# A change to a kernel

A Trainium2 kernel in raw Bass. Each change is traced through the code before it is run; then its result is given, and at the end why.

## The inputs

From the reference program:

~~~python
D_MODEL = 1024
BATCH = 1
SEQ = 256
DEPTH = 2
CTX_LEN = 256
GRID_W = 64
N_EVEN = (DEPTH + 1) // 2
N_ODD = DEPTH // 2
EPS = 1e-6
MLA_HEADS = 8
QK_NOPE = 64
QK_ROPE = 32
QK_HEAD = QK_NOPE + QK_ROPE
V_HEAD = 64
Q_LORA = 384
KV_LORA = 256
ROPE_BASE = 10000.0
Q_BLOCK = 128
FNET_GROUPS = 4
FNET_GROUP_W = 128
FNET_W = FNET_GROUPS * FNET_GROUP_W
CONF_GROUPS = 4
CONF_W = 512
CONF_WIDTH = 31
SC_W = 512
SC_WIDTH = 3
D_FF = -(-8 * D_MODEL // (3 * 256)) * 256
EVEN_KV_END = Q_LORA + KV_LORA + QK_ROPE
EVEN_IN = EVEN_KV_END + FNET_W
EVEN_MIX = MLA_HEADS * V_HEAD + FNET_W
ODD_IN = 2 * CONF_W + 3 * SC_W
ODD_MIX = CONF_W + SC_W
DEPTH_2 = 1
N_MIXERS = 2
N_MOD = 6
NORM_EPS = 1e-6
NA_HEADS = 16
NA_HEAD_DIM = D_MODEL // NA_HEADS
NA_WIN_H = 8
NA_WIN_W = 16
HY_FILTER_WIDTH = 64
HY_EMB_DIM = 33
HY_BANDS = (HY_EMB_DIM - 1) // 2
HY_SHORT_WIDTH = 3
HY_DECAY_TARGET = 1e-2
HY_SHORT_DECAY_PCT = 0.3
HY_LONG_DECAY_PCT = 1.5
D_FF_2 = 2816
FFN_CONV_WIDTH = 3
def setup_inputs(seed=0):
    out = dict(first_inputs(seed))
    for name, value in second_inputs(seed + 1).items():
        if name != "x":
            out[name + "_2"] = value
    return out
def setup_inputs(seed=0):
    import zlib
    import numpy as np
    out = dict(_drawn_inputs(seed))
    spreads = {}
    factors = {'ctx': 4.611,
     'a_q_ln_g': 8.0,
     'a_kv_ln_g': 8.0,
     'a_w_uq': 2.678,
     'a_w_uk': 2.957,
     'a_q_norm_g': 8.0,
     'a_k_norm_g': 8.0,
     'b_conf_dw_b': 8.0,
     'b_conf_ln_g': 7.388,
     'b_conf_ln_b': 8.0,
     'l0_norm1_2': 8.0,
     'l0_na_q_gain_2': 8.0,
     'l0_na_k_gain_2': 8.0,
     'l0_na_rpb_2': 8.0,
     'l0_ffn_conv_b_2': 31.669,
     'l0_norm2_2': 8.0}
    for name, (base, spread) in spreads.items():
        noise = np.random.default_rng([zlib.crc32(name.encode()), seed]).standard_normal(out[name].shape)
        drawn = base * np.exp(spread * noise) if base else spread * noise
        out[name] = jnp.asarray(drawn.astype(out[name].dtype))
    for name, factor in factors.items():
        out[name] = (out[name] * factor).astype(out[name].dtype)
    return out
~~~

## The kernel

This version passes the check below. Parts that the changes do not touch are left out, as marked.

~~~python
import math
from contextlib import ExitStack
import numpy as np
import concourse.bass as bass
from concourse import mybir
P = 128
D = 1024
KT = D // P
T = 256
F_FF = 2816
FT = F_FF // P
EPS = 1e-6
LAYERS = 3
MODS = 6 * KT
MLA_H, NOPE, ROPE_D, QK, VH = 8, 64, 32, 96, 64
QL_T, KVL_T, FN_T = 3, 2, 4
CONF_K, SC_K, CG = 31, 3, 4
NA_H, NA_D, GRID_W, WIN = 16, 64, 64, 16
ROWS = T // GRID_W
# ... lines 20 to 22 left out
BLK = KT * P
RING = 6
AGRP = 4
# ... lines 26 to 45 left out
N_A = LAYERS * MODS
# ... lines 47 to 84 left out
    out, at = {}, 0
    for name, n in sizes:
        out[name] = (at, at + n)
        at += n
    return out, at
PARAMS, N_PARAMS = columns([
    ("c", LAYERS * KT * 2), ("ada_b", LAYERS * MODS), ("norm1", LAYERS * KT), ("norm2", LAYERS * KT),
    ("q_ln", QL_T), ("kv_ln", KVL_T), ("q_norm", 1), ("k_norm", 1), ("k_nope", 1),
    ("conf_dw", CG * CONF_K), ("conf_b", CG), ("ln_g", CG), ("ln_b", CG), ("sc_dw", CG * SC_K),
    ("na_q", 1), ("na_k", 1), ("ff_conv", FT * 4)])
N_SELECT = 142
CONSTS, N_CONSTS = columns([
    ("ident", P), ("ones", 1), ("of_pair", 2), ("of_rope", MLA_H), ("of_query", 1), ("of_cond", 2), ("cos", T),
    ("sin", T), ("dft_c", 2 * P), ("dft_n", 2 * 2 * T), ("mask", GRID_W)])
# ... lines 99 to 106 stand in the diff
    t = np.zeros((P, N_CONSTS), np.float32)
    def put(name, a):
        c0, _ = CONSTS[name]
        t[:a.shape[0], c0:c0 + a.shape[1]] = a
    put("ident", np.eye(P))
    put("ones", np.ones((P, 1)))
    row = np.arange(P)[:, None]
    put("of_pair", (row // NA_D == np.arange(2)).astype(np.float32))
    put("of_rope", np.repeat((row >= NOPE) & (row < QK), MLA_H, axis=1).astype(np.float32))
    put("of_query", (row < QK).astype(np.float32))
    put("of_cond", (row % 32 == np.arange(2)).astype(np.float32))
    per_axis = ROPE_D // 4
    inv = np.float32(10000.0) ** (-np.arange(per_axis, dtype=np.float32) / np.float32(per_axis))
    n = np.arange(T)
# ... lines 121 to 131 left out
    norm = 1.0 / math.sqrt(T * P)
    both = np.stack([np.cos(w) * norm, -np.sin(w) * norm])
# ... lines 134 to 139 left out
def program(nc, weights, ada, xt_in, ctx1_in, ctx2_in, params_in, consts_in, rpb_in, out_t):
# ... lines 141 to 144 left out
    with ctx:
# ... lines 146 to 185 left out
        bank = [ctx.enter_context(nc.psum_tensor(f"bank{i}", [P, 2 * T], fp)) for i in range(8)]
# ... lines 187 to 240 left out
        cond_copied = sem("cond_row_copied")
# ... lines 242 to 267 left out
        def place_tile(name, b, taken, made=None):
            if made is None:
                made_count[b] += 1
                made = (full[b], made_count[b])
            tiles[name] = (b, made, last_taken[b])
            last_taken[b] = taken
        def used(w):
            return (w_used, w + 1)
        def place_stat(name, b):
            place_tile(("sum", name), b, (root_ready, STAT_ORDER.index(name) + 1))
        def place_norm(n):
            place_stat(("norm", n), 7)
            place_tile(("inv", n), 4 if n == 1 else 5, (tmp_ready, KT * (n + 1)))
        def place_rows(g):
            n = row_place(g)
            place_tile(("rows", g), 2 if n in (1, 3) else 6, (ada_copied, n + 1), (a_used, AGRP * (n + 1)))
            place_tile(("columns", g), (3, 4)[n % 2] if n < 4 else 6, (mod_ready, n + 1), (ada_turned, n + 1))
        def place_cond(n, b0):
            for half in range(2):
                place_tile(("cond", n, half), b0 + half, (cond_copied, 2 * n + half + 1))
        for g in ROW_GROUPS[:4]:
            place_rows(g)
        place_norm(0)
        place_norm(1)
        place_cond(0, 0)
        for j in range(N_IN0):
            place_tile(("in0", j), j % 4, (kr_taken, 1) if j == 9 else (lat_ready, j + 1), used(W_IN0 + j))
        place_stat("ql", 5)
        place_tile(("inv", "ql"), 6, (ltmp_ready, QL_T))
        place_stat("kv", 7)
        place_tile(("inv", "kv"), 4, (ltmp_ready, QL_T + KVL_T))
        for g in range(FN_T):
            place_tile(("dft1", g), (2, 3, 0, 5)[g], (f1_ready, g + 1))
        for g in range(FN_T):
            place_tile(("dft2", g), 2 + g % 2, (o_lo, g + 1))
        for u in range(8):
            place_tile(("pj", u), u % 2, (unit_ready, u + 1), None if u < 7 else used(W_UK))
        place_stat("mq", 5)
        place_stat("mk", 7)
        for t in range(4):
            place_tile(("v0", t), t, (v_ready, t + 1), None if t < 3 else used(W_UV))
        for h in range(MLA_H):
            place_tile(("inv", "mk", h), 4 + h % 2, (head_ready, h + 1))
# ... lines 311 to 314 left out
        def place_attention(name, heads, at0, o0):
            for n in range(2 * heads):
                place_tile((name, "sc", n), (7, 0, 1, 6)[n % 4], (exp_ready, at0 + n + 1))
                place_tile((name, "tr", n), 2 + n % 2, turned_by(name, at0, n))
            for p in range(heads // 2):
                place_tile((name, "o", p), 4 + p % 2, (o_normed, at0 // 4 + p + 1))
        def place_ffn(layer):
            if layer == 0:
                place_stat(("norm", 5), 4)
# ... lines 324 to 326 left out
            for j in range(KT):
                place_tile(("out", layer, j), j % 4, (x_updated, 2 * KT * layer + j + 1),
# ... lines 329 to 331 left out
                place_rows((24, 27)[layer])
            if layer == 1:
                place_tile(("inv", 5), 6, (tmp_ready, KT * 6))
            for b in range(4):
                place_tile(("acc", layer, b), b, (x_updated, KT * (2 * layer + 1) + 2 * b + 2),
                           used((W_FF0, W_FF1, W_FF2)[layer] + 3 * FT - 1))
            for s in range(2):
                place_tile(("up", layer, s), 4 + s, (ff_mul, FT * (layer + 1) + s + 1), used(-1))
        place_attention("mla", MLA_H, 0, 4)
        place_ffn(0)
        place_norm(3)
        place_rows(25)
        for j in range(N_IN1):
            g = j // 2
            taken = ((sc_out, j - 15) if j >= 16 else (conf_ready, g + 1) if j % 2
                     else (sg_ready, g + 1) if j < 8 else (scc_ready, g - 3))
            place_tile(("in1", j), j % 4, taken, used(W_IN1 + j))
        place_cond(1, 4)
        for half in range(2):
            place_tile(("csum", half), 4, (cen_ready, half + 1))
            place_stat(("conf", half), 5)
            place_tile(("inv", "conf", half), 5, (cn_ready, half + 1))
        place_ffn(1)
        place_norm(6)
        for j in range(16):
            place_tile(("qk", j), j % 3, (unit_ready, 8 + j + 1), used(W_K2 + j))
            place_stat(("qk", j), 3 + 4 * (j % 2))
            place_tile(("inv", "qk", j), 4 + j % 2, (head_ready, MLA_H + j + 1))
        for half in range(2):
            for t in range(4):
                place_tile(("v2", half, t), ((6, 1, 2, 0), (3, 4, 5, 2))[half][t], (v_ready, 4 + 4 * half + t + 1),
                           used(W_V2 + 4 * half + 3) if t == 3 else None)
        place_attention("na", NA_H, 16, 16)
        place_ffn(2)
        for s in range(2):
            place_tile(("gate", s), 6 + s, (ff_pad, FT), used(-1))
# ... lines 368 to 397 left out
        def _(sp):
            def load_w(w, s):
                if w - RING in WHOLE:
                    sp.wait_ge(w_used, w - RING + 1)
                elif w >= RING:
# ... lines 403 to 405 left out
            def ada_to(n):
                while ada_next[0] < n:
# ... lines 408 to 411 left out
                    else:
# ... lines 413 to 416 left out
                        elif old >= 0:
# ... lines 418 to 442 left out
        def _(pool):
# ... lines 444 to 451 left out
            def add_squares(n):
                v = sq_of(n)
                for k in range(1, POOLED[n]):
                    pool.wait_ge(*squared(n, k))
                    nc.gpsimd.tensor_tensor(v[:, 0, :], v[:, 0, :], v[:, k, :], ADD).then_inc(added, 1)
                    pooled[0] += 1
                    if k + 1 < POOLED[n]:
                        pool.wait_ge(added, pooled[0])
            def mask_bias(h):
                pool.wait_ge(b_loaded[h % BIAS_HOMES], 16 * (h // BIAS_HOMES + 1))
                nc.gpsimd.tensor_tensor(bias_of(h), bias_of(h), cc("mask").unsqueeze(2).broadcast_to([P, GRID_W, DRS]),
                                        ADD).then_inc(bias_ready, 1)
            pooled = [0]
            add_squares(0)
            add_squares(1)
            pool.wait_ge(rope_ready, 1)
# ... lines 468 to 475 stand in the diff
                    continue
                pool.wait_ge(taps_made, m + 1)
                if k > 1:
                    pool.wait_ge(pool_taps, added_to(m - 1))
                first = tap[:, (m - 1) % TAP_RING, :] if k == 1 else cacc[:, g, :]
                nc.gpsimd.tensor_tensor(cacc[:, g, :], first, tap[:, m % TAP_RING, :], ADD).then_inc(pool_taps, 1)
                if k == POOL_K - 1:
                    pool.wait_ge(pool_taps, added_to(m))
                    pool.wait_ge(base_ready, POOL_CONV.index(g) + 1)
                    nc.gpsimd.tensor_tensor(cacc[:, g, :], cacc[:, g, :], ccen[:, g, :], ADD).then_inc(pool_taps, 1)
            add_squares(4)
            add_squares(6)
            pool.wait_ge(s_tab, 16)
            pool.wait_ge(ada_summed, AGRP * sums_before(24))
# ... lines 490 to 502 left out
            add_squares(7)
        @block.scalar
        def _(act):
# ... lines 506 to 515 left out
                    if n not in WHOLE:
                        split_hi(n, n % RING, n // RING + 1)
                    hi_next[0] += 1
            def warm(func):
                act.wait_ge(const_ready, 2)
                nc.scalar.activation(warmed[:], eps[:], func).then_inc(act_seq, 1)
                steps[0] += 1
                act.wait_ge(act_seq, steps[0])
            def root(name, width, bias=eps):
                b = wait_tile(act, ("sum", name))
                c0, c1 = STATS[name]
                nc.scalar.activation(stat[:, c0:c1], b[:, 0:c1 - c0], ACT.Sqrt, bias=bias[:], scale=1.0 / width)\
                    .then_inc(root_ready, 1)
            def ada_copy(g):
                b = wait_tile(act, ("rows", g))
                if row_place(g):
                    act.wait_ge(ada_turned, row_place(g))
                nc.scalar.copy(ada_s[:], b[:, :]).then_inc(ada_copied, 1)
            def cond_copy(n):
                for half in range(2):
                    b = wait_tile(act, ("cond", n, half))
                    nc.scalar.copy(cond_row[n][:, half * 512:(half + 1) * 512], b[:, :]).then_inc(cond_copied, 1)
            def square(n, k):
                src, upd = NORMS[n][0], UPDATES[n]
                if k == 0 and n < 2:
                    act.wait_ge((s_x, s_ctx)[n], 16)
                if k == 0 and n == 5:
                    act.wait_ge(s_ctx, 32)
                if src == "x" and upd:
                    act.wait_ge(x_updated, KT * (upd - 1) + k + 1)
                v = ctxT if src == "c" else xT
                nc.scalar.activation(sq_of(n)[:, k, :], v[:, k, :], ACT.Square)\
                    .then_inc(ctx_sq if n == 5 else sq_ready, 1)
            def norm_root(n):
                act.wait_ge(const_ready, 2)
                root(("norm", n), D)
            def shift(n, k):
                _, c0, col, layer, which = NORMS[n]
                act.wait_ge(tmp_ready, KT * n + k + 1)
                sh = mods[:, layer, 3 * KT * which + k, col:col + 1]
                nc.scalar.activation(h_hi[:, k, c0:c0 + T], tmp[:, k, :], ACT.Identity, bias=sh).then_inc(hhi_ready, 1)
            def norm(n):
                for k in range(KT):
                    shift(n, k)
            def project_out(w0, n):
                for j in range(KT):
                    split_to(w0 + max(j + LEAD, 5))
                    if j:
                        square(n, j - 1)
                    if j in (1, 2, 3, 4) and n == 2:
                        square(5, 2 * j - 2)
# ... lines 567 to 575 stand in the diff
                act.wait_ge(nmax_ready, at0 + n + 1)
                if n >= PROBS:
                    act.wait_ge(full_of((name, "tr", n - PROBS)), tiles[name, "tr", n - PROBS][1][1])
                nc.scalar.activation(prob[:, n % PROBS, :], b[:, :], ACT.Exp, bias=nmax[:, n:n + 1],
                                     scale=query_scale(n), accum_out=rsum[:, n:n + 1]).then_inc(exp_ready, 1)
            def attention(name, heads, at0, o0, query_scale, w_next, begun=0):
                def turned(n):
                    if name == "na" and n % 4 == 3:
                        return
                    b = wait_tile(act, (name, "tr", n))
                    j, e = n // 2, n % 2
                    if j >= 2:
                        act.wait_ge(pv_done, at0 + 2 * (j - 1))
                    nc.scalar.copy(probT[:, j % 2, e, :, :], b[:, :].rearrange("p (k q) -> p k q", k=4))\
# ... lines 590 to 649 left out
                    high(0)
                    hi(7, splits_on)
                    activate(1)
                    if layer == 2:
                        gelu(1)
                    high(1)
                    hi(8, splits_on and more)
                    hi(9, splits_on and more)
                warm(ACT.Silu if layer < 2 else ACT.Gelu)
                for i in range(FT // 2 - (layer == 2)):
                    turn(i, more=layer or i < FT // 2 - 1)
                if layer == 2:
                    turn(FT // 2 - 1, splits_on=False)
                hi_next[0] = w0 + 3 * FT + (LEAD if layer else 2)
# ... lines 664 to 670 stand in the diff
            warm(ACT.Sqrt)
            ada_copy(2)
            norm_root(0)
            split_to(1)
            for k in range(4):
                shift(0, k)
            ada_copy(1)
            ada_copy(3)
# ... lines 679 to 684 stand in the diff
            def query_hi(k):
                act.wait_ge(ltmp_ready, k + 1)
                nc.scalar.copy(q_hi[k], tmp[:, 4 + k, :]).then_inc(lhi_ready, 1)
            for j in range(N_IN0):
                if j == 0:
                    for k in range(KT):
                        square(1, k)
                split_to(W_IN0 + j + LEAD)
                if j == 3:
                    norm_root(1)
                if j == 4:
                    act.wait_ge(lat_ready, QL_T)
                    latent_square(1024, work[:, 0:768])
                if j == 5:
                    root("ql", QL_T * P)
# ... lines 700 to 705 left out
                if j == 9:
                    root("kv", KVL_T * P)
# ... lines 708 to 733 left out
            root("mq", 1, eps_q)
            root("mk", QK)
# ... lines 736 to 739 left out
            mq0 = STATS["mq"][0]
# ... lines 741 to 748 left out
            norm_root(3)
            split_to(W_IN1 + 3)
            norm(3)
# ... lines 752 to 767 left out
            for j in range(N_IN1):
# ... lines 769 to 776 left out
                if j == 4:
                    cond_copy(1)
# ... lines 779 to 783 left out
                elif 8 <= j < 16 and j % 2 == 0:
# ... lines 785 to 796 left out
            root(("conf", 0), P)
            split_to(W_OUT1 + 5)
            centred_square(1)
            root(("conf", 1), P)
# ... lines 801 to 815 left out
            norm_root(6)
            norm(6)
# ... lines 818 to 838 left out
        def _(dve):
# ... lines 840 to 872 left out
            def sum_mod_blocks(n):
                for m in range(sums_next[0], sums_next[0] + n):
                    g, s = SUM_GROUPS[m // AGRP], m % AGRP
                    later = g >= N_A // AGRP // LAYERS * 2
                    if s == 0 and g in (SUM_GROUPS[0], 28):
                        dve.wait_ge(cond_copied, 2 * later + 2)
# ... lines 879 to 885 left out
            def invert(name):
                c0, c1 = STATS[name]
                dve.wait_ge(root_ready, STAT_ORDER.index(name) + 1)
                nc.vector.reciprocal(stat[:, c0:c1], stat[:, c0:c1]).then_inc(inv_ready, 1)
            def norm_gain(n):
                src, c0, col, layer, which = NORMS[n]
                m0 = 3 * KT * which
                if n == 1:
                    invert(("norm", 1))
                    dve.wait_ge(s_ctx, 16)
                if n == 5:
                    dve.wait_ge(s_ctx, 32)
                if n not in (0, 1, 5):
                    invert(("norm", n))
                if n == 5:
                    dve.wait_ge(mod_ready, len(ROW_GROUPS))
                else:
                    wait_mods(dve, MOD_GROUPS[n])
                step(nc.vector.scalar_tensor_tensor(
                    out=gain[:], in0=mods[:, layer, m0 + KT:m0 + 2 * KT, col], scalar=1.0,
                    in1=pc("norm2" if which else "norm1", KT * layer, KT), op0=ADD, op1=MUL))
# ... lines 907 to 918 left out
            def norm(n):
                norm_gain(n)
                norm_tiles(n, 0, KT)
            def norm_tiles(n, k0, k1):
                scale(n, k0)
                scale(n, k0 + 1)
                for k in range(k0, k1):
                    if k + 2 < k1:
                        scale(n, k + 2)
                    shift_low(n, k)
# ... lines 929 to 932 left out
            def maximum(name, n):
# ... lines 934 to 948 left out
                else:
                    step(nc.vector.tensor_reduce(nmax[:, n:n + 1], b[:, :], AX.X, ALU.max, negate=True))
                    c = STATS["mq"][0] + row_of(n)
# ... lines 952 to 989 left out
                    if name == "mla":
                        sum_mod_blocks(1)
                if name == "na":
                    turned(2 * heads - 1)
                out_lo(heads // 2 - 2)
                out_normed(heads // 2 - 1)
                out_lo(heads // 2 - 1)
            def project_out(layer, w0):
                wait_mods(dve, 12 * layer + 6)
                for j in range(KT):
                    split_to(w0 + max(j + LEAD, 5))
                    if layer == 1 and j == 6:
                        ada_take(26)
                    b = wait_tile(dve, ("out", layer, j))
# ... lines 1004 to 1011 stand in the diff
                def turn(i, splits_on=True, more=True):
                    def lo(j, on=True):
                        if on:
                            split_lo(3 * 2 * i + (w0 + j), (w0 + j) % RING, 3 * 2 * i + splits_to(w0 + j))
                    def convolve(s):
                        at = PARAMS["ff_conv"][0]
                        nc.vector.tensor_copy(taps[:, s, :], par[:, bass.ds(8 * i + (at + 4 * s), 4)])\
                            .then_inc(dve_seq, 1)
                        dve.wait_ge(dve_seq, 2 * i + (seq[0] + s + 1))
                        dve.wait_ge(ff_pad, 2 * i + (s + 1))
                        nc.vector.tensor_scalar(cv[:, s, 0, :], gpad[:, s, 0:T], taps[:, s, 0:1], None, MUL)\
                            .then_inc(ff_cv, 1)
                        for m in (1, 2):
                            dve.wait_ge(ff_cv, 6 * i + (3 * s + m))
# ... lines 1026 to 1043 left out
                    if layer == 1 and i == 3:
                        norm_gain(5)
# ... lines 1046 to 1100 left out
            invert(("norm", 0))
# ... lines 1102 to 1105 left out
            norm_tiles(0, 0, 4)
# ... lines 1107 to 1111 left out
            norm_tiles(0, 4, KT)
# ... lines 1113 to 1124 left out
            for j in range(N_IN0):
                split_to(W_IN0 + j + LEAD)
                if j == 3:
                    norm_gain(1)
                if j == 5:
                    invert("ql")
# ... lines 1131 to 1135 left out
                if j == 7:
                    dve.wait_ge(hlo_ready, 2 * KT)
                    inv = wait_tile(dve, ("inv", "ql"))
# ... lines 1139 to 1145 left out
                if j == 9:
                    invert("kv")
# ... lines 1148 to 1158 left out
            inv = wait_tile(dve, ("inv", "kv"))
# ... lines 1160 to 1185 left out
            for u in range(4, 8):
# ... lines 1187 to 1190 left out
                for e in range(2):
                    rows = slice(e * NOPE, (e + 1) * NOPE)
                    ins = nc.vector.tensor_scalar(keysT[0:NOPE, 2 * (u - 4) + e, :], b[rows, :], pc("k_nope")[rows, :],
                                                  None, MUL)
                ins.then_inc(unit_ready, 1)
            invert("mq")
            invert("mk")
            sum_mod_blocks(3)
            dve.wait_ge(unit_ready, 8)
            for h in range(MLA_H):
                inv = wait_tile(dve, ("inv", "mk", h))
                dve.wait_ge(rope_placed, h + 1)
                nc.vector.tensor_tensor(keysT[0:QK, h, :], keysT[0:QK, h, :], inv[0:QK, :], MUL).then_inc(head_ready, 1)
                if h in (4, 7):
                    maximum("mla", h // 2 - 2 + h % 2)
                    maximum("mla", h // 2 - 1 + h % 2)
# ... lines 1207 to 1213 stand in the diff
            norm_tiles(3, 0, KT)
            split_to(W_IN1 + 3)
            tap_list = [(g, k) for g in range(CG) if g not in POOL_CONV for k in range(CONF_K)]
            taps_done, tap_seq = [0], {}
            def conv_taps(n):
                for g, k in tap_list[taps_done[0]:taps_done[0] + n]:
                    src = confp[:, g, 1 + k:1 + k + T]
                    wk = pc("conf_dw", CONF_K * g + k)
                    acc = bank[7][:, (k % 2) * T:(k % 2 + 1) * T]
                    if k < 2:
                        if g == tap_list[-1][0]:
                            dve.wait_ge(conv_done, 1)
                        ins = nc.vector.tensor_scalar(acc, src, wk, pc("conf_b", g) if k == 0 else 0.0, MUL, ADD)
                    else:
# ... lines 1228 to 1279 left out
            def conf_normed(half):
                g = 2 * half
                inv = wait_tile(dve, ("inv", "conf", half))
# ... lines 1283 to 1290 left out
            for j in range(N_IN1):
# ... lines 1292 to 1300 left out
                elif 8 <= j < 16 and j % 2:
# ... lines 1302 to 1307 left out
                elif j >= 16:
# ... lines 1309 to 1329 left out
            invert(("conf", 0))
# ... lines 1331 to 1334 left out
            invert(("conf", 1))
# ... lines 1336 to 1343 left out
            norm(4)
            ffn(1)
            norm(6)
            for j in range(17):
# ... lines 1348 to 1357 left out
                if j:
# ... lines 1359 to 1361 left out
                    invert(("qk", i))
# ... lines 1363 to 1371 left out
            norm(7)
            ffn(2)
        @block.tensor
        def _(pe):
# ... lines 1376 to 1383 left out
            def ada_rows(g, ks=range(KT)):
                b = bank[tiles["rows", g][0]]
                home = a_raw if g in RAW_STREAM else vals
                if ks[0] == 0:
                    if row_place(g) < 2:
                        pe.wait_ge(ada_cleared, row_place(g) + 1)
                    write_tile(pe, ("rows", g))
                for k in ks:
                    s, part = k // 2, k % 4
                    if k % 2 == 0:
                        if g in RAW_STREAM:
                            pe.wait_ge(a_loaded[s], 16 * RAW_STREAM.index(g) + 16)
                        else:
                            pe.wait_ge(fourth_loaded[s], 16)
                    ins = nc.tensor.matmul(b[32 * part:32 * part + 2, :], cs[:, g // (MODS // AGRP), k, :],
                                           home[:, s, (k % 2) * 512:(k % 2 + 1) * 512], start=(k < 4), stop=(k >= 4),
                                           tile_position=(0, 32 * part))
                    if k % 2:
                        ins.then_inc(a_used, 1)
# ... lines 1403 to 1407 left out
                                           start=True, stop=True)
                ins.then_inc(ada_turned, 1)
            def sums(name, tiles_of, select):
                b = write_tile(pe, ("sum", name))
                n = select.shape[1]
                for t, parts in enumerate(tiles_of):
                    for k, part in enumerate(parts):
                        ins = nc.tensor.matmul(b[:, t * n:(t + 1) * n], part, select, start=(k == 0),
                                               stop=(k == len(parts) - 1))
                ins.then_inc(full_of(("sum", name)), 1)
            def spread(name, cols, m=P):
                b = write_tile(pe, name)
                for t, c in enumerate(cols):
                    ins = nc.tensor.matmul(b[0:m, t * P:(t + 1) * P], c, ident, start=True, stop=True)
# ... lines 1422 to 1429 stand in the diff
            def norm_sums(n, part=slice(None)):
                order = sum_order(n)
                b = bank[tiles["sum", ("norm", n)][0]]
                for k in order[part]:
                    if k == order[0]:
                        write_tile(pe, ("sum", ("norm", n)))
                    if k:
                        pe.wait_ge(*squared(n, k))
                    else:
                        pe.wait_ge(added, sum(POOLED[m] - 1 for m in SQ_ORDER[:SQ_ORDER.index(n) + 1]))
                    for t in range(2):
                        ins = nc.tensor.matmul(b[:, t:t + 1], sq_of(n)[:, k, t * P:(t + 1) * P], ones,
                                               start=(k == order[0] and t == 0), stop=(k == order[-1] and t == 1))
                    if k == order[-1]:
                        ins.then_inc(full_of(("sum", ("norm", n))), 1)
            def norm_spread(n):
                pe.wait_ge(inv_ready, STAT_ORDER.index(("norm", n)) + 1)
                c0 = STATS["norm", n][0]
                spread(("inv", n), [column(c0), column(c0 + 1)])
            def hold_clock(b, n):
                for _ in range(n):
                    nc.tensor.matmul(bank[b][:, :], ident, con[:, 0:2 * T], start=True, stop=True)
            def norm(n, rows=None):
# ... lines 1453 to 1469 stand in the diff
                b = write_tile(pe, name)
                split_ready(w)
                for k in range(KT):
                    if k in between:
                        between[k]()
                    if after_norm is not None:
                        pe.wait_ge(hlo_ready, KT * after_norm + k + 1)
                    a = wtile(w, k * P, P)
                    ins = split3(b[:, 0:n], a[0], a[1], rhs(h_hi, k), rhs(h_lo, k), k == 0, k == KT - 1)
                ins.then_inc(w_used, 1)
            def project_four(names, w, rhs, order, ready, between={}):
                banks = [write_tile(pe, name) for name in names]
                split_ready(w + len(names) - 1)
                for k in order:
# ... lines 1484 to 1486 left out
                    for j, b in enumerate(banks):
# ... lines 1488 to 1497 left out
            def scores(name, rows, j):
                for n in (2 * j, 2 * j + 1):
                    b = write_tile(pe, (name, "sc", n))
                    q, k = rows(2 * (j // 2) + n % 2)
# ... lines 1502 to 1504 left out
            def attention(name, heads, at0, rows, values, values_ready, begun):
# ... lines 1506 to 1533 left out
                for j in range(begun, 2):
                    scores(name, rows, j)
                for j in range(heads):
                    turn(2 * j)
                    turn(2 * j + 1)
                    if j + 2 < heads:
                        if name == "mla" and j == 0:
                            pe.wait_ge(head_ready, MLA_H)
                        scores(name, rows, j + 2)
                    if j:
                        weigh(j - 1)
                weigh(heads - 1)
            def project_out(layer, w0):
                def mixed_ready(k):
                    return (o_lo, 8 * layer + (1 + (k if layer == 2 else (k + 4) % KT)))
                order = list(range(KT)) if layer == 2 else [4, 5, 6, 7, 0, 1, 2, 3]
                def second_half_sums():
                    conf_squares(1)
                    ada_rows(26, range(4))
                    conf_spread(1)
                between = {5: lambda: conf_sum(1), 7: lambda: conf_spread(0), 0: second_half_sums,
                           2: lambda: ada_rows(26, range(4, KT))} if layer == 1 else {}
                project_four([("out", layer, j) for j in range(4)], w0, mixed, order, mixed_ready, between)
                for j in range(4, KT):
# ... lines 1558 to 1565 stand in the diff
                    def up(s):
                        b = tiles[("up", layer, s)][0]
                        pe.wait_ge(ff_mul, 2 * i + (g0 + s + 1))
                        write_tile(pe, ("up", layer, s))
                        if layer == 2:
                            write_tile(pe, ("gate", s))
                        ws = [w0 + 2 * s + e for e in range(2)]
                        outs = [bank[b][:, e * T:(e + 1) * T] if layer < 2 else bank[b][:, 0:T] if e
                                else bank[tiles["gate", s][0]][:, 0:T] for e in range(2)]
                        if isinstance(i, int) and i == 0 and s == 0:
                            pe.wait_ge(split_done, splits_to(ws[1]))
                            for k in range(KT):
                                pe.wait_ge(hlo_ready, KT * (2, 4, 7)[layer] + k + 1)
                                for e in range(2):
                                    a = wtile(ws[e], k * P, P)
# ... lines 1581 to 1616 left out
                    norm_spread(5)
                with pe.Fori(2, FT // 2 - 1) as i:
                    turn(i)
                turn(FT // 2 - 1)
            pe.wait_ge(cs_ready, 1)
            def first_products(ks):
                for k in ks:
                    pe.wait_ge(hlo_ready, k + 1)
                    for j in range(2):
                        if k == 0:
                            write_tile(pe, ("in0", j))
                            split_ready(W_IN0 + j)
                        a = wtile(W_IN0 + j, k * P, P)
                        ins = split3(bank[tiles["in0", j][0]][:, 0:T], a[0], a[1], xs(h_hi, k), xs(h_lo, k), k == 0,
# ... lines 1631 to 1639 stand in the diff
            ada_columns(2)
            norm_spread(0)
            ada_rows(1)
            first_products(range(0, 2))
            ada_rows(3, range(4))
            ada_columns(1)
# ... lines 1646 to 1652 stand in the diff
                sums("ql", [[lsq[:, 1024 + k * T + t * P:1024 + k * T + (t + 1) * P] for k in range(QL_T)]
                            for t in range(2)], ones)
            def key_sums():
                pe.wait_ge(lsq_ready, 1 + KVL_T)
                sums("kv", [[lsq[:, k * 512 + t * P:k * 512 + (t + 1) * P] for k in range(KVL_T)] for t in range(4)],
                     ones)
            for j in range(2, N_IN0):
                if j < 7:
                    project(("in0", j), W_IN0 + j, xs, T)
                else:
                    project(("in0", j), W_IN0 + j, both, 2 * T, 1 if j == 7 else None, {4: key_sums} if j == 9 else {})
                if j == 2:
                    norm_sums(1)
                if j == 3:
# ... lines 1667 to 1669 left out
                if j == 6:
                    pe.wait_ge(inv_ready, STAT_ORDER.index("ql") + 1)
                    c0 = STATS["ql"][0]
                    spread(("inv", "ql"), [column(c0 + t) for t in range(2)])
            pe.wait_ge(s_tab, 16)
            for g in range(FN_T):
# ... lines 1676 to 1680 left out
                if g == 1:
                    pe.wait_ge(inv_ready, STAT_ORDER.index("kv") + 1)
                    c0 = STATS["kv"][0]
                    spread(("inv", "kv"), [column(c0 + t) for t in range(4)])
# ... lines 1685 to 1717 left out
            def unit_sums(u):
                pe.wait_ge(usq_ready, u + 1)
                if u < 4:
                    b = write_tile(pe, ("sum", "mq")) if u == 0 else bank[tiles["sum", "mq"][0]]
# ... lines 1722 to 1726 left out
                    if u == 3:
                        ins.then_inc(full_of(("sum", "mq")), 1)
                        pe.wait_ge(full_of(("sum", "mq")), tiles["sum", "mq"][1][1])
                        pe.sem_inc(w_used, N_UQ)
                else:
                    b = bank[tiles["sum", "mk"][0]]
                    if u == 4:
                        write_tile(pe, ("sum", "mk"))
# ... lines 1735 to 1742 left out
                    if u == 7:
                        ins.then_inc(full_of(("sum", "mk")), 1)
# ... lines 1745 to 1764 left out
            pe.wait_ge(inv_ready, STAT_ORDER.index("mk") + 1)
            c0 = STATS["mk"][0]
            def latent_rows(h):
                return querT[0:QK, h, :], keysT[0:QK, h, :]
            for h in range(MLA_H):
                spread(("inv", "mk", h), [column(c0 + t * MLA_H + h, QK) for t in range(4)], QK)
# ... lines 1771 to 1775 left out
            norm(2, 24)
            ffn(0)
            norm(3, 25)
# ... lines 1779 to 1786 left out
            def conf_squares(half):
                pe.wait_ge(csq_ready, half + 1)
                sums(("conf", half), [[csq[:, g, t * P:(t + 1) * P]] for g in (2 * half, 2 * half + 1) for t in range(2)],
                     ones)
            def conf_spread(half):
                pe.wait_ge(inv_ready, STAT_ORDER.index(("conf", half)) + 1)
                c0 = STATS["conf", half][0]
                spread(("inv", "conf", half), [column(c0 + t) for t in range(4)])
# ... lines 1795 to 1803 left out
            for j in range(2, N_IN1):
# ... lines 1805 to 1808 left out
                if j == 4:
                    cond_spread(1)
# ... lines 1811 to 1815 left out
            norm(4, 27)
# ... lines 1817 to 1832 left out
            norm_sums(6)
# ... lines 1834 to 1837 left out
            def spread_qk(i):
                pe.wait_ge(inv_ready, STAT_ORDER.index(("qk", i)) + 1)
# ... lines 1840 to 1846 left out
            for j in range(17):
                if j < 3:
                    key_part(j, T, range(KT))
                elif j < 16:
# ... lines 1851 to 1857 left out
            def head_rows(h):
                rows = slice((h % 2) * NA_D, (h % 2 + 1) * NA_D)
                return querT[rows, h // 2, :], keysT[rows, h // 2, :]
            for half in range(2):
                banks = [bank[tiles["v2", half, t][0]] for t in range(4)]
                for q4 in range(4):
# ... lines 1864 to 1871 left out
                    for e in range(2):
                        k = 2 * q4 + e
                        a = wtile(w, e * 512, 512)
                        for t in range(4):
                            if k == 0:
                                write_tile(pe, ("v2", half, t))
                            ins = split3(banks[t][:, :], h_hi[:, k, t * P:(t + 1) * P], h_lo[:, k, t * P:(t + 1) * P],
# ... lines 1879 to 1884 left out
            norm(7)
            ffn(2)
def pack_weights(i):
# ... lines 1888 to 1899 left out
    q, kv, kr, fn = np.split(a, [QL_T * P, (QL_T + KVL_T) * P, (QL_T + KVL_T) * P + ROPE_D], axis=1)
    swapped = np.r_[QK - ROPE_D // 2:QK, NOPE:QK - ROPE_D // 2]
    across(W_IN0, np.concatenate([q, fn, kv, np.zeros((D, NOPE), np.float32), kr, kr[:, swapped - NOPE]], axis=1))
# ... lines 1903 to 1924 left out
def pack_ada(i):
    m = np.stack([i["ada_w"][0], i["ada_w"][1], i["l0_w_mod_2"]])
    m = m.reshape(LAYERS, AGRP, 2, P, MODS // AGRP, AGRP * P)
    rows = m.transpose(0, 4, 1, 3, 2, 5).reshape(N_A // AGRP, AGRP, P, BLK)
    sums = m.reshape(LAYERS, D, MODS // AGRP, AGRP, P).transpose(0, 2, 3, 4, 1).reshape(N_A // AGRP, AGRP, P, BLK)
    rows[SUM_GROUPS] = sums[SUM_GROUPS]
    return np.ascontiguousarray(rows.reshape(N_A, P, BLK))
# ... lines 1932 to 1963 left out
def pack_rpb(rpb):
    rows = rpb[:, WIN // 2 - ROWS:WIN // 2 - 1 + ROWS, :]
    side = (TOEP - rpb.shape[2]) // 2
    t = np.pad(rows[:, ::-1], ((0, 0), (0, 0), (side, side))).transpose(0, 2, 1)
# ... lines 1968 to 1983 left out
~~~

## The check

Each version is built for the chip and then run in the instruction-level simulator with its race detector on. The run must end, and the outputs must be finite and agree with the reference within bounds. A version can fail by a data race, a semaphore race, a deadlock, NaN or inf, wrong values, a read of memory that it has not written, or a refusal by the build. The simulator fills memory that was never written with NaN and refuses most reads of bytes that still belong to an earlier tile.

## Change 1, to the kernel above

~~~diff
--- before.py
+++ after.py
@@ -99,8 +99,8 @@
 STATS, N_STAT = columns(
     [(("norm", n), 2) for n in range(8)] + [("kv", 4), ("ql", 2), ("mq", 2 * MLA_H), ("mk", 4 * MLA_H), (("conf", 0), CG), (("conf", 1), CG)]
     + [(("qk", j), 8 if j < 8 else 4) for j in range(16)])
-SQ_ORDER = (0, 1, 5, 2, 3, 4, 6, 7)
-STAT_ORDER = ([("norm", 0), ("norm", 1), "ql", "kv", "mq", "mk", ("norm", 5), ("norm", 2), ("norm", 3), ("conf", 0),
+SQ_ORDER = (0, 1, 2, 5, 3, 4, 6, 7)
+STAT_ORDER = ([("norm", 0), ("norm", 1), "ql", "kv", "mq", "mk", ("norm", 2), ("norm", 5), ("norm", 3), ("conf", 0),
                ("conf", 1),
                ("norm", 4), ("norm", 6)] + [("qk", j) for j in range(16)] + [("norm", 7)])
 def constant_table():
@@ -468,8 +468,8 @@
             pool.wait_ge(o_lo, FN_T)
             for h in range(MLA_H):
                 nc.gpsimd.tensor_copy(keysT[NOPE:QK, h, :], rope_k[NOPE:QK, :]).then_inc(rope_placed, 1)
+            add_squares(2)
             add_squares(5)
-            add_squares(2)
             add_squares(3)
             for m, (g, k) in enumerate(POOL_TAPS):
                 if k == 0:
@@ -567,9 +567,9 @@
                         square(5, 2 * j - 1)
                 warm(ACT.Sqrt)
                 square(n, KT - 1)
+                norm_root(n)
                 if n == 2:
                     norm_root(5)
-                norm_root(n)
                 norm(n)
             def exponential(name, at0, query_scale, n):
                 b = wait_tile(act, (name, "sc", n))
@@ -664,7 +664,6 @@
             act.wait_ge(s_par, 16)
             nc.scalar.activation(cs[:].rearrange("p l k c -> p (l k c)"), pc("c", 0, LAYERS * KT * 2), ACT.Silu)\
                 .then_inc(cs_ready, 1)
-            cond_copy(0)
             ada_copy(0)
             for k in range(KT):
                 square(0, k)
@@ -679,6 +678,7 @@
             split_to(3)
             for k in range(4, KT):
                 shift(0, k)
+            cond_copy(0)
             lsq = sq[:, :, :].rearrange("p k t -> p (k t)")
             def latent_square(c0, src):
                 nc.scalar.activation(lsq[:, c0:c0 + src.shape[1]], src, ACT.Square).then_inc(lsq_ready, 1)
@@ -1004,8 +1004,6 @@
                     nc.vector.scalar_tensor_tensor(out=xT[:, j, :], in0=b[:, 0:T],
                                                    scalar=mods[:, layer, 2 * KT + j, 0:1], in1=xT[:, j, :],
                                                    op0=MUL, op1=ADD).then_inc(x_updated, 1)
-                if layer == 0:
-                    invert(("norm", 5))
             def ffn(layer):
                 w0, g0 = (W_FF0, W_FF1, W_FF2)[layer], FT * layer
                 split_to(w0 + LEAD - 1)
@@ -1207,7 +1205,9 @@
             attention("mla", MLA_H, 0, 4, W_OUT0)
             add_mod_biases(sums_before(10))
             project_out(0, W_OUT0)
-            norm(2)
+            norm_gain(2)
+            invert(("norm", 5))
+            norm_tiles(2, 0, KT)
             ffn(0)
             norm_gain(3)
             split_to(W_IN1 + 2)
@@ -1422,8 +1422,8 @@
                 ins.then_inc(full_of(name), 1)
             def column(c, m=P):
                 return stat[:, c:c + 1].broadcast_to([P, m])
-            def cond_spread(n):
-                for half in range(2):
+            def cond_spread(n, halves=range(2)):
+                for half in halves:
                     spread(("cond", n, half), [cs[:, 2 * n, 4 * half + k, 0:1].broadcast_to([P, P]) for k in range(4)])
             def sum_order(n):
                 return [0, *range(POOLED[n], KT)] if n in (2, 4, 7) else [*range(POOLED[n], KT), 0]
@@ -1453,17 +1453,19 @@
                 early, late = ((slice(0, -1), slice(-1, None)) if n in (2, 4, 7) else (slice(0, 0), slice(0, None)))
                 norm_sums(n, early)
                 if rows:
-                    ada_rows(rows, range(2) if n in (2, 4) else range(4))
+                    ada_rows(rows, range(2))
                 else:
                     hold_clock(6, 3)
                 norm_sums(n, late)
-                if rows:
-                    ada_rows(rows, range(2, 4) if n in (2, 4) else range(4, 6))
+                if n == 2:
+                    norm_sums(5)
+                elif rows:
+                    ada_rows(rows, range(2, 4))
                 else:
                     hold_clock(6, 2)
                 norm_spread(n)
                 if rows:
-                    ada_rows(rows, range(4, KT) if n in (2, 4) else range(6, KT))
+                    ada_rows(rows, range(2 if n == 2 else 4, KT))
                 else:
                     hold_clock(6, 6)
             def project(name, w, rhs, n, after_norm=None, between={}):
@@ -1558,8 +1560,6 @@
                     if layer == 1 and j == 6:
                         ada_columns(26)
                     project(("out", layer, j), w0 + j, mixed, T)
-                if layer == 0:
-                    norm_sums(5)
             def ffn(layer):
                 w0, g0 = (W_FF0, W_FF1, W_FF2)[layer], FT * layer
                 def turn(i):
@@ -1631,9 +1631,9 @@
                                      k == KT - 1)
                         if k == KT - 1:
                             ins.then_inc(w_used, 1)
+            ada_rows(0)
             pe.wait_ge(s_con, 16)
-            cond_spread(0)
-            ada_rows(0)
+            cond_spread(0, range(1))
             ada_columns(0)
             ada_rows(2)
             norm_sums(0)
@@ -1646,7 +1646,9 @@
             ada_rows(3, range(4, KT))
             first_products(range(2, 3))
             ada_columns(3)
-            first_products(range(3, KT))
+            first_products(range(3, 4))
+            cond_spread(0, range(1, 2))
+            first_products(range(4, KT))
             lsq = sq[:, :, :].rearrange("p k t -> p (k t)")
             def query_sums():
                 pe.wait_ge(lsq_ready, 1)
~~~

### Trace

1. The hunks, in the diff's order.
   - `SQ_ORDER` and `STAT_ORDER` put norm 2 ahead of norm 5. This moves counts on `added`, `root_ready` and `inv_ready`.
   - Pool runs `add_squares(2)` before `add_squares(5)`.
   - Act runs `norm_root(n)` before `norm_root(5)`.
   - Act moves `cond_copy(0)` from before `ada_copy(0)` to after the second group of shifts (`cond_copied`, `cond_row[0]`).
   - DVE loses `invert(("norm", 5))` at the end of `project_out`. It gains it between `norm_gain(2)` and `norm_tiles(2, 0, KT)`.
   - PE's `cond_spread` takes `halves`.
   - PE's `norm` uses new `ada_rows` ranges and calls `norm_sums(5)` when n is 2; the call in `project_out` goes.
   - PE's start-up runs `ada_rows(0)` first, then cond half 0. Cond half 1 comes between `first_products(range(3, 4))` and `first_products(range(4, KT))`.

2. The two orders against their issuers. In `STAT_ORDER` norm 2 has index 6 and norm 5 index 7. `place_stat` sets the taker of a sum bank to `(root_ready, index + 1)`, so 7 and 8. Act now roots n = 2 and then 5, giving 7 then 8. DVE inverts norm 2 inside `norm_gain(2)` (a wait for 7) and then norm 5 (a wait for 8). PE's `norm_spread(2)` waits `inv_ready` 7. Pool's order 0, 1, 2, 5, 3 matches `SQ_ORDER`, and `norm_sums` takes its `added` count from the same tuple. These counts agree.

3. Do the moved norm 5 sums form a cycle around norm 2? PE in `norm(2, 24)` runs early sums of 2, rows 24 for k 0..1, late sums of 2, `norm_sums(5)`, then `norm_spread(2)`. `norm_sums(5)` needs the squares of 5, which act issues in `project_out` for j = 1..4 with n == 2, and Pool's sums of them, which follow norm 2's. Act's last `square(2, KT - 1)` needs only `x_updated`. Bank 4 for the norm 5 sum is released by `o_normed`, a DVE count reached in attention. DVE's `invert(("norm", 5))` needs `root_ready` 8, from act's root after `norm_sums(5)`. None of these waits on `norm_spread(2)`. Closed.

4. Coverage of `ada_rows` in `norm`. For n = 2: k 0..1, then `range(2, 8)`. For the other rows users: 0..1, 2..3, 4..7. Norm 3 formerly ran 0..3, 4..5, 6..7. All eight k appear once in ascending order, so `a_used` keeps its totals, with start at k < 4 and stop at k >= 4.

5. The start-up on PE, with its banks. `place_cond(0, 0)` gives cond half 0 bank 0 and half 1 bank 1, each through `place_tile(("cond", n, half), b0 + half, (cond_copied, 2 * n + half + 1))`. So the takers are `cond_copied` 1 and 2. The next tile placed in bank 0 is `("in0", 0)` and in bank 1 `("in0", 1)`, by `place_tile(("in0", j), j % 4, ...)`. `place_tile` stores `last_taken[b]` in the tile, which gives:
   - `("in0", 0)`: bank 0, predecessor taken at `cond_copied` >= 1.
   - `("in0", 1)`: bank 1, predecessor taken at `cond_copied` >= 2.

   The four row groups use banks 2 and 6 and their columns 3, 4 or 6; norms 0 and 1 use 7, 4 and 5. Nothing else lies between cond and in0 in banks 0 and 1. No hunk touches these placements.

6. PE's new order, by hand: `ada_rows(0)`; wait `s_con`; cond half 0 into bank 0; `ada_columns(0)`; `ada_rows(2)`; `norm_sums(0)`; `ada_columns(2)`; `norm_spread(0)`; `ada_rows(1)`; `first_products(range(0, 2))`; `ada_rows(3, range(4))`; `ada_columns(1)`; `ada_rows(3, range(4, KT))`; `first_products(range(2, 3))`; `ada_columns(3)`; `first_products(range(3, 4))`; cond half 1; the rest. The first part needs no constants for `ada_rows(0)`, which reads `cs` and the ada home only.

7. The first trip of `first_products`: k = 0, j = 0 calls `write_tile(pe, ("in0", 0))`. The body of `write_tile` is among the left-out lines; the third field that `place_tile` records, `last_taken[b]`, is the condition for reuse of the bank, so PE waits there for `cond_copied` >= 1. Can act reach its copy of half 0?

8. Act's new order: `ada_copy(0)`, the squares, `ada_copy(2)`, `norm_root(0)`, `split_to(1)`, `shift(0, 0..3)`, `ada_copy(1)`, `ada_copy(3)`, `split_to(3)`, `shift(0, 4..7)`, then `cond_copy(0)`. `ada_copy(3)` begins with `wait_tile(act, ("rows", 3))`, which requires the group 3 rows matmuls. PE issues those after `first_products(range(0, 2))`. So PE at in0 0 waits for `cond_copied` 1, act before `cond_copy(0)` waits for rows 3, and rows 3 is behind PE's wait. The cycle is closed on every schedule, since each engine's stream is in program order.

9. The second bank on its own: k = 0, j = 1 calls `write_tile(pe, ("in0", 1))`, needing `cond_copied` 2. That increment comes from act's copy of half 1, which waits for half 1's matmuls in bank 1. PE issues them only after `first_products(range(3, 4))`, later than the wait. This is a cycle by PE's order alone, whatever act does. In the old text both spreads preceded in0 and act copied them first, so both waits were met.

10. Could the outcome be a corruption instead of a stop? Were those waits absent, `cond_spread` half 1 with `start=True` would land in bank 1 in the middle of in0 1's accumulation, between k = 3 and k = 4. The Trainium skill's PSUM page says such a start clears the bank's written bits, so partial sums would be lost. With the recorded takers the stop comes first.

11. Other engines meanwhile: DVE's `sum_mod_blocks` waits `cond_copied` 2 at group `SUM_GROUPS[0]`, which would also never come. No earlier failure is visible before PE's in0 wait: rows 0, 2 and 1 and norm 0 proceed with their own banks.

12. Weighing. The norm 2 and norm 5 exchange is consistent. The split of the cond spread is not: banks 0 and 1 still belong to cond ahead of in0 in the placement, while PE writes in0 before cond half 1 and act copies cond only after rows 3. Both cycles are certain on every schedule. The forecast is that PE, act and DVE stop in start-up and the run hangs.

Verdict before the run: it deadlocks (chance of passing: 4 in 100).

### Result

The version deadlocked.

~~~text
DeadlockException: Deadlock detected!
simulate(): machine quiescent with 9 timeline(s) still parked — deadlock:
  Core 0: PE waits for ACT, ACT waits for PE.
  The program has branches, so an instruction said to be still to come may never run.
  Core 0: PE is stuck at I-5718 (EventSemaphore, just before kernel.py:1377): cond_row_copied (Sem147) is 0 and must be >= 1. ACT I-1273 (TensorCopy, kernel.py:537) would add 1, but comes 8 instructions after I-1258, where ACT is stuck; 3 more instructions would add to it.
  Core 0: ACT is stuck at I-1258 (EventSemaphore, just before kernel.py:533): ada_block_used (Sem122) is 12 and must be >= 16. PE I-5737 (Matmult, kernel.py:1398) would add 1, but comes 16 instructions after I-5718, where PE is stuck; 19 more instructions would add to it.
  Core 0: SP is stuck at I-98 (DMACopy, kernel.py:404): w_split_done (Sem120) is 2 and must be >= 3. DVE I-3434 (TensorTensor, kernel.py:848) would add 1, but comes 12 instructions after I-3411, where DVE is stuck; 214 more instructions would add to it.
  Core 0: DVE is stuck at I-3411 (TensorTensor, kernel.py:862): ada_turned (Sem145) is 2 and must be >= 3. PE I-5746 (Matmult, kernel.py:1407) would add 1, but comes 23 instructions after I-5718, where PE is stuck; 5 more instructions would add to it.
  Core 0: PL is stuck at I-927 (TensorTensor, kernel.py:
~~~

## Trying a fix

Steps 8 and 9 found both cycles. The message shows the first: PE needs `cond_row_copied` 1 and holds 0; ACT, at rows 3, needs `ada_block_used` 16 and holds 12. The patch gives half 0 an earlier copy and half 1 a bank free of in0: bank 6.

~~~diff
--- before.py
+++ after.py
@@ -283,12 +283,12 @@
             place_tile(("rows", g), 2 if n in (1, 3) else 6, (ada_copied, n + 1), (a_used, AGRP * (n + 1)))
             place_tile(("columns", g), (3, 4)[n % 2] if n < 4 else 6, (mod_ready, n + 1), (ada_turned, n + 1))
-        def place_cond(n, b0):
-            for half in range(2):
-                place_tile(("cond", n, half), b0 + half, (cond_copied, 2 * n + half + 1))
+        def place_cond(n, banks):
+            for half, b in enumerate(banks):
+                place_tile(("cond", n, half), b, (cond_copied, 2 * n + half + 1))
         for g in ROW_GROUPS[:4]:
             place_rows(g)
         place_norm(0)
         place_norm(1)
-        place_cond(0, 0)
+        place_cond(0, (0, 6))
         for j in range(N_IN0):
             place_tile(("in0", j), j % 4, (kr_taken, 1) if j == 9 else (lat_ready, j + 1), used(W_IN0 + j))
@@ -347,5 +347,5 @@
                      else (sg_ready, g + 1) if j < 8 else (scc_ready, g - 3))
             place_tile(("in1", j), j % 4, taken, used(W_IN1 + j))
-        place_cond(1, 4)
+        place_cond(1, (4, 5))
         for half in range(2):
             place_tile(("csum", half), 4, (cen_ready, half + 1))
@@ -532,6 +532,6 @@
                     act.wait_ge(ada_turned, row_place(g))
                 nc.scalar.copy(ada_s[:], b[:, :]).then_inc(ada_copied, 1)
-            def cond_copy(n):
-                for half in range(2):
+            def cond_copy(n, halves=range(2)):
+                for half in halves:
                     b = wait_tile(act, ("cond", n, half))
                     nc.scalar.copy(cond_row[n][:, half * 512:(half + 1) * 512], b[:, :]).then_inc(cond_copied, 1)
@@ -671,4 +671,5 @@
             ada_copy(2)
             norm_root(0)
+            cond_copy(0, range(1))
             split_to(1)
             for k in range(4):
@@ -679,5 +680,5 @@
             for k in range(4, KT):
                 shift(0, k)
-            cond_copy(0)
+            cond_copy(0, range(1, 2))
             lsq = sq[:, :, :].rearrange("p k t -> p (k t)")
             def latent_square(c0, src):
~~~

Act now copies half 0 after `norm_root(0)`, which needs nothing behind PE's in0 write. Half 1 follows rows 1 in bank 6 and precedes the inverse of `ql`, in PE order as in the placement, so the counts follow. Remaining risks are a DVE wait for `cond_copied` 2 in a left-out line before half 1 can be copied, and a fault of the norm 2 and 5 exchange that the stop hid. Chance of passing: 77 in 100.

The patched version passed the check.

The run confirms that both start-up cycles are gone and that neither risk of the forecast came true; the patched version was not run on a chip. The patch cures the fault. It gives up part of the change: ACT copies half 0 before `split_to(1)` again, while half 1 keeps its late copy. The DVE risk rested on left-out lines. Bank 6 for half 1 and the earlier copy were run only together.

## Why change 1 failed

The deciding rule comes from the code's own waits: a tile in a reused bank waits for the taker of the tile placed before it. Before the change, PE issued both cond spreads ahead of in0, and act copied both halves before `ada_copy(0)`, so the waits of `("in0", 0)` and `("in0", 1)` were met.

A chip would hang too: they are semaphore waits in the program, and the Trainium skill's page on hangs names unsatisfiable waits as a cause.

The trace in hindsight. The forecast was right, and steps 7 and 8 decided it. Step 7 rested on the left-out body of `write_tile`; the printed wait for `cond_row_copied` confirms it.

Step 5 is false in a detail: "their columns 3, 4 or 6". With `(3, 4)[n % 2] if n < 4 else 6`, the columns of the first four groups use banks 3 and 4 only. The conclusion on banks 0 and 1 is untouched.

Step 9's second cycle, in bank 1, was not reached, as PE stopped earlier. The patched version does not have it: half 1 sits in bank 6. Step 10's corruption was not run either. The code of steps 2 to 4, on the norm 2 and norm 5 exchange and the `ada_rows` ranges, stands in the patched version, which passed.

To carry over. When a copy that frees a PSUM bank, or the write that it copies, is moved later, find the next tile placed in that bank. Check that nothing the copy needs, by its own wait or by the waits ahead of it on its engine, depends on that tile's first write or on what its writer issues after it. Do so for each half when a spread is split.
